# A change to a kernel

A Trainium2 kernel in raw Bass. Each change is traced through the code before it is run; then its result is given, and at the end why.

## The inputs

From the reference program:

~~~python
D_MODEL = 1024
BATCH = 1
SEQ = 256
DEPTH = 1
A_HEADS = 8
A_HEAD_DIM = 64
A_WIDTH = A_HEADS * A_HEAD_DIM
DILATED_PATTERNS = ((128, 1), (512, 4), (2048, 16))
BAND_BLOCK = 128
REL_BUCKETS = 32
REL_MAX_DIST = 2048
M_HEADS = 8
M_NOPE = 64
M_ROPE = 32
M_V = 64
M_Q_LORA = 768
M_KV_LORA = 256
M_WIDTH = M_HEADS * M_V
ROPE_THETA = 10000.0
Q_BLOCK = 128
D_FF = -(-8 * D_MODEL // (3 * 256)) * 256
N_MOD = 6
EPS = 1e-6
NEG_INF = -1e30
IN_SIZES = (3 * A_WIDTH, M_Q_LORA, M_KV_LORA, M_ROPE, D_MODEL, D_MODEL)
IN_WIDTH = 3 * A_WIDTH + M_Q_LORA + M_KV_LORA + M_ROPE + 2 * D_MODEL
IN_SPLIT_POINTS = (3 * A_WIDTH,
                   3 * A_WIDTH + M_Q_LORA,
                   3 * A_WIDTH + M_Q_LORA + M_KV_LORA,
                   3 * A_WIDTH + M_Q_LORA + M_KV_LORA + M_ROPE,
                   3 * A_WIDTH + M_Q_LORA + M_KV_LORA + M_ROPE + D_MODEL)
D_MIX = D_MODEL
N_GROUPS = 4
GROUP = D_MIX // N_GROUPS
HEAD_DIM = 64
LRU_CONV = 4
LRU_C = 8.0
def setup_inputs(seed=0):
    out = dict(first_inputs(seed))
    for name, value in second_inputs(seed + 1).items():
        if name != "x":
            out[name + "_2"] = value
    return out
def setup_inputs(seed=0):
    import zlib
    import numpy as np
    out = dict(_drawn_inputs(seed))
    spreads = {}
    factors = {'rel_bias': 2.682,
     'g_mix': 6.827,
     'g_q_lora': 8.0,
     'g_kv_lora': 7.329,
     'lru_b_gates_2': 8.0,
     'fox_f_bias_2': 30.888,
     'fox_qk_norm_2': 6.251,
     'nsa_qk_norm_2': 7.085,
     'nsa_gate_bias_2': 8.0,
     'out_norm_2': 3.675,
     'norm_ffn_2': 4.633,
     'rel_bias_2': 3.49}
    for name, (base, spread) in spreads.items():
        noise = np.random.default_rng([zlib.crc32(name.encode()), seed]).standard_normal(out[name].shape)
        drawn = base * np.exp(spread * noise) if base else spread * noise
        out[name] = __import__('jax').numpy.asarray(drawn.astype(out[name].dtype))
    for name, factor in factors.items():
        out[name] = (out[name] * factor).astype(out[name].dtype)
    return out
~~~

## The kernel

This version passes the check below. Parts that the changes do not touch are left out, as marked.

~~~python
import math
from contextlib import ExitStack
import numpy as np
import concourse.bass as bass
from concourse import mybir
P = 128
SEQ = 256
TT = SEQ // P
D = 1024
KC = D // P
A_HEADS, HD = 8, 64
AW = A_HEADS * HD
Q_LORA, KV_LORA, ROPE = 768, 256, 32
HALF = ROPE // 2
MH, NOPE, MV = 8, 64, 64
MQ = NOPE + ROPE
D_FF = -(-8 * D // (3 * 256)) * 256
FC = D_FF // P
GROUP = D // 4
FOX_HEADS = NSA_HEADS = GROUP // HD
CMP_LEN, CMP_STRIDE = 32, 16
NCMP = (SEQ - CMP_LEN) // CMP_STRIDE + 1
# ... lines 23 to 41 left out
TOKW = GROUP + 2 * HD + FOX_HEADS + 3 * NSA_HEADS
# ... lines 43 to 50 left out
RAW = 6
HL = 6
AHEAD = 4
PW = 1024
# ... lines 55 to 103 left out
def build(nc, I, out):
    f32, f32r, i32 = mybir.dt.float32, mybir.dt.float32r, mybir.dt.int32
    ALU, ACT = mybir.AluOpType, mybir.ActivationFunctionType
    mult, add, sub = ALU.mult, ALU.add, ALU.subtract
# ... lines 108 to 119 left out
    def ada_piece(q):
        a, b = PIECES[q]
        w = (b - a) * P
        kn = PW // (2 * w)
# ... lines 124 to 194 left out
    order, count = [], [0, 0]
    for split, _ in panels:
        order.append(count[split])
        count[split] += 1
    def nth(name, k=0):
        return order[at[name]] + k
    ctx = ExitStack()
    with ctx:
# ... lines 203 to 209 left out
        xT = sb("xT", [P, KC, SEQ])
        sq = sb("sq", [P, KC, SEQ])
        nrm3 = sb("nrm3", [P, SEQ])[:, :]
        tot = sb("tot", [P, SEQ])
        g_cols = sb("g_cols", [P, KC, 2])
        h2 = sb("h2", [P, KC, 2, SEQ], f32r)
        h_hi, h_lo = h2[:, :, 0, :], h2[:, :, 1, :]
        mix_hi = sb("mix_hi", [P, KC, SEQ], f32r)
        mix_lo = sb("mix_lo", [P, KC, SEQ], f32r)
# ... lines 219 to 226 left out
        half1 = sb("half1", [P, P])
# ... lines 228 to 251 left out
        q_tm, k_tm = take(TT, MH, MQ), take(TT, MH, MQ)
        m_v = take(TT, MH * MV)
        kr = take(TT, 1, ROPE)
# ... lines 255 to 268 left out
        by_tok = take(TT, TOKW)
        f_v, fg = by_tok[:, :, 0:GROUP], by_tok[:, :, GROUP + P:TOKW]
        n_v = by_tok[:, :, GROUP:GROUP + P].rearrange("p t (a b) -> p t a b", b=HD)
        nqT = take(2, SEQ)
        kcvc, kcvc_x, kskw, kskw_x = (take(SEQ) for _ in range(4))
        gate2 = take(TT, 12)
        gb_row = take(12)
        xb = take(2, 16, NCMP)
# ... lines 277 to 281 left out
        hid = take(2, 16)
        kcT = take(16)
        kcq = take(16)
        v_c = take(HD, rows=16)
        w2k = take(2, HD)
        w2v = take(HD)
# ... lines 288 to 292 left out
        rinv = take(SEQ, rows=NROW)
        free = bias[:, 0:A_HEADS, :].rearrange("p a b -> p (a b)")
        yT = free[:, 0:KC * SEQ].rearrange("p (a b) -> p a b", b=SEQ)
        xc = free[:, 8 * SEQ:10 * SEQ].rearrange("p (a b) -> p a b", b=SEQ)
# ... lines 297 to 302 stand in the diff
        pos_f = col(4, 2)
        invq, invkv = col(6, 2), col(8, 2)
        nm, den, rec, mx = (small[:, 96 + 8 * i:104 + 8 * i] for i in range(4))
        ccol = small[:, 28:36]
        rms, inv = small[:, 64:66], small[:, 66:68]
        rms_two, inv_two = small[:, 68:72], small[:, 92:96]
        warm, yrms = col(74), small[:, 84:92]
        gg = small[:, 76:84]
# ... lines 311 to 313 left out
        cosT, sinT = sb("cosT", [P, TT, HALF]), sb("sinT", [P, TT, HALF])
        ps = [ctx.enter_context(nc.psum_tensor(f"ps{i}", [P, 512], f32)) for i in range(8)]
# ... lines 316 to 322 left out
        NWIDE = ps[7][:, 0:SEQ].rearrange("p (t a) -> p t a", a=P)
        NSUM = NWIDE[:, :, 0:1].rearrange("p t a -> p (t a)")
        NRM, NRM2 = ps[7][:, SEQ:512], ps[6][:, 0:SEQ]
# ... lines 326 to 328 left out
        hi_done, lo_done, panel_used = sem("hi_done"), sem("lo_done"), sem("panel_used")
        mod_step, ada_used, cmp_used = sem("mod_step"), sem("ada_used"), sem("cmp_used")
        S = {}
        def s(name):
            if name not in S:
                S[name] = sem(name)
            return S[name]
# ... lines 336 to 396 left out
        outputs, freed = [], []
        lin_freed = [0, 0]
        def output(name, k=0, free=None):
            b = len(outputs) % 2
            if free is None:
                lin_freed[b] += 1
                free = ("lin_free%d" % b, lin_freed[b])
# ... lines 404 to 406 left out
        L = {}
# ... lines 408 to 428 left out
        def lin(l, n=SEQ, a=0):
            return LIN[l % 2][:, a:a + n]
        def bank_of(f, j):
            return LIN[(L["ffn%d" % f][0] + j) % 2]
        def await_out(eng, l):
            eng.wait_ge(panel_used, outputs[l] + 1)
        def free_name(l):
            return "lin_free%d" % (l % 2)
        def vcol(name, c=0, n=1):
            return vb[:, VB[name] + c:VB[name] + c + n]
        QK2 = [("kskw", 0, kskw, "nsa_kskw"), ("nq", 0, nqT[:, 0, :], "nsa_q"), ("nq", 1, nqT[:, 1, :], "nsa_q"),
# ... lines 440 to 474 left out
        def hi_lo(m, a, n):
            return w_hi[:, m % HL, a:a + n], w_lo[:, m % HL, a:a + n]
# ... lines 477 to 501 left out
        def _(sp):
            def load(n, parts, i=0):
                if n >= RAW:
                    o = n - RAW
                    if panels[o][0]:
                        sp.wait_ge(lo_done, order[o] + 1 + i * 6)
                    else:
                        sp.wait_ge(*((mod_step, mod_count[order[o] + 1]) if order[o] < ADA_FIRST else
                                     (ada_used, order[o] + 1 - ADA_FIRST) if order[o] < ADA else
                                     (cmp_used, order[o] + 1 - ADA)))
                for a, kn, c, off, w, src in parts:
                    dst = raw[:, n % RAW, a:a + kn * c].rearrange("p (k n) -> p k n", n=c)[:, :, off:off + w]
                    sp.dma_start(dst, src).then_inc(raw_in[n % RAW], 16)
            def ffn(f):
                n0 = at["ffn%d" % f]
                def one(n, what, j, i=0):
                    kn, c, src = f_src(f, what, j)
# ... lines 519 to 546 left out
            sp.wait_ge(s("out_done"), 16 * TT)
# ... lines 548 to 550 left out
            def ahead(self, m):
                while self.next < min(m + 1 + AHEAD, NS):
                    self.part(self.next, 0)
                    self.next += 1
        @block.scalar
        def _(act):
            A = nc.scalar.activation
            line = Line(act, "act_step")
            def split_hi(m, i):
                n = index_of[m]
                act.wait_ge(raw_in[n % RAW], raw_count[n] + i * 16)
                if m >= HL:
                    act.wait_ge(panel_used, m - HL + 1 + i * 6)
                w = widths[m]
                A(w_hi[:, m % HL, 0:w], raw[:, n % RAW, 0:w], ACT.Copy).then_inc(hi_done, 1)
            split = Splitter(split_hi)
            for name in ("in_id", "in_va", "in_x"):
                for dst, src in loads[name]:
                    act.dma_start(dst, src).then_inc(s(name), 16)
# ... lines 570 to 583 left out
            def square(c, base=None):
                if base is not None:
                    act.wait_ge(s("x_ready"), base + c + 1)
                line(A(sq[:, c, :], xT[:, c, :], ACT.Square), "sq_ready")
            def root(k):
                act.wait_ge(s("ss_done"), k)
# ... lines 590 to 592 left out
            def high(k, c, shift=None):
                act.wait_ge(s("h_ready"), 8 * k + c + 1)
# ... lines 595 to 598 left out
            def highs(k, shift=None):
                for c in range(KC):
                    high(k, c, shift)
# ... lines 602 to 619 left out
            def latent_high(n):
                c = LAT_ORDER[n]
                act.wait_ge(panel_used, nth("lat%d" % (KC - 1)) + 1)
# ... lines 623 to 629 left out
            await_out(act, l)
            line(A(krT, lin(l)[0:ROPE, :], ACT.Copy), free_name(l))
            for c, l in enumerate(L["aq"] + L["ak"]):
                split.ahead(outputs[l])
                await_out(act, l)
# ... lines 635 to 652 left out
            for t, l in enumerate(L["av"]):
                await_out(act, l)
# ... lines 655 to 662 left out
            act.wait_ge(panel_used, nth("uq", 5) + 1)
            for b in range(4):
                t, q = b // 2, b % 2
                line(A(q_tm[:, t, 4 * q:4 * q + 4, :].rearrange("p a b -> p (a b)"), ps[b][:, 0:384], ACT.Copy,
                       scale=invq[:, t:t + 1]), "q_copied")
# ... lines 668 to 670 left out
            act.wait_ge(panel_used, nth("ukv", 1) + 1)
            for b in range(4):
# ... lines 673 to 676 left out
                line(A(m_v[:, t, 256 * q:256 * q + 256].rearrange("p (h c) -> p h c", c=MV), v[:, :, NOPE:], ACT.Copy,
                       scale=invkv[:, t:t + 1]), "v_copied")
# ... lines 679 to 701 left out
            def gate_copy(c):
                l = L["gate"][c]
                await_out(act, l)
# ... lines 705 to 758 left out
            def ffn(f):
                m0 = nth("ffn%d" % f)
                assert split.next == m0 + AHEAD, (split.next, m0)
                def hidden(j, i, more):
# ... lines 763 to 765 left out
                    act.wait_ge(panel_used, m0 + f_pos("g", j) + 1 + i * 6)
# ... lines 767 to 774 left out
                    act.wait_ge(panel_used, m0 + f_pos("u", j) + 1 + i * 6)
                    line(A(u_part[:, j % 2, :], UP[j % 2][:, SEQ:512], ACT.Copy), "u_part")
                    act.wait_ge(s("hf_done"), J + 1 + i * 2)
                    if j >= 2:
                        act.wait_ge(panel_used, m0 + f_pos("d", j - 2) + 1 + i * 6)
                    line(A(g_hi[:, j % 2, :], hf[:, j % 2, :], ACT.Copy), "g_hi")
# ... lines 781 to 790 left out
                    line.skip(name, 2 * (ITER - 1))
                split.next = e + 3 * FC - 4
                more = [m for m in range(split.next, split.next + 3) if m < NS]
                hidden(FC - 1, 0, more)
                split.next += len(more)
# ... lines 796 to 808 stand in the diff
                split.ahead(outputs[l])
                await_out(act, l)
                line(A(sq[:, q, :], lin(l), ACT.Square), "qk_sq")
                line(A(dst, lin(l), ACT.Copy), free_name(l))
            def fill(q):
                l = L["fill"][q]
# ... lines 815 to 830 stand in the diff
            line(A(cf[:, 1, :], cf[:, 1, :], ACT.Exp, scale=-1.0))
            line.settle()
            line(A(cf[:, 1, :], cf[:, 1, :], ACT.Ln, bias=ones[0:FOX_HEADS, 0:1]), "f_log")
            latent(5)
            latent(6)
            fill(0)
            act.wait_ge(s("qk_ss"), 1)
            line(A(rinv, ps[0][0:NROW, 0:SEQ], ACT.Sqrt, scale=1.0 / HD, bias=eps_c[0:NROW]), "qk_rms")
            fill(1)
# ... lines 840 to 851 stand in the diff
            for q in range(4):
                l = L["lru"][q // 2]
                act.wait_ge(s("lru_mm"), 2 * (q // 2) + 2)
                line(A((ra, ia)[q // 2][:, q % 2, :], lin(l, SEQ, SEQ * (q % 2)), ACT.Sigmoid,
# ... lines 856 to 858 left out
            for c in range(2):
                line(A(yT[:, c, :], ra[:, c, :], ACT.Tanh, scale=spt[7][:, c:c + 1]), "lru_tanh")
            for c in range(2):
                line(A(ra[:, c, :], ra[:, c, :], ACT.Exp, scale=spt[6][:, c:c + 1]), "lru_a")
            def y_square(n):
                for x in range(2):
                    line(A(sq[:, Y_SQ[n] + x, :], yT[:, Y_ROWS[2 * n] + x, :], ACT.Square), "y_sq")
            def y_root(n):
                act.wait_ge(s("y_ss"), n + 1)
                line(A(yrms[:, 2 * n:2 * n + 2], YSUM[:, 2 * n:2 * n + 2], ACT.Sqrt, scale=1.0 / GROUP, bias=eps_c), "y_rms")
            def y_high(n):
                for x in range(2):
                    c = Y_ROWS[2 * n] + x
                    act.wait_ge(s("y_ready"), 2 * n + x + 1)
                    line(A(mix_hi[:, c, :], yT[:, c, :], ACT.Copy), "y_hi")
            for g in PAIRS[0]:
                exps(g)
            fill(EARLY)
# ... lines 877 to 923 left out
            for n, c in enumerate(X_ORDER):
                act.wait_ge(s("x_ready"), 24 + n + 1)
# ... lines 926 to 934 left out
        def _(dve):
            V = nc.vector
            line = Line(dve, "dve_step")
            stt = V.scalar_tensor_tensor
            def split_lo(m, i):
                n, w = index_of[m], widths[m]
                dve.wait_ge(hi_done, m + 1 + i * 6)
                V.tensor_tensor(w_lo[:, m % HL, 0:w], raw[:, n % RAW, 0:w], w_hi[:, m % HL, 0:w].bitcast(f32),
                                sub).then_inc(lo_done, 1)
# ... lines 944 to 954 left out
            def total(c, k):
                if c >= 1:
                    dve.wait_ge(s("sq_ready"), 8 * (k - 1) + c + 1)
# ... lines 958 to 975 left out
            def mod_part(m):
# ... lines 977 to 980 left out
                for j in range(kn):
                    k = k0 + j
                    src, dst = raw[:, n % RAW, j * w:(j + 1) * w], mod_acc[:, q % 2, k % 2, 0:w]
# ... lines 984 to 996 left out
            def scaled(c):
                line.settle()
                line(stt(out=sq[:, c, :], in0=xT[:, c, :], scalar=gs[:, 0, c:c + 1], in1=NRM, op0=mult, op1=mult), "h_ready")
            def low0(c):
                dve.wait_ge(s("h_hi"), c + 1)
# ... lines 1002 to 1030 left out
            for q, ms in enumerate(mods_of):
# ... lines 1032 to 1034 left out
                if q == 1:
                    dve.wait_ge(s("x_copied"), 4)
                    dve.wait_ge(s("inv_ready"), 1)
# ... lines 1038 to 1049 left out
            def normed(k, gain, shift=None):
                def low(c):
                    dve.wait_ge(s("h_hi"), 8 * k + c + 1)
                    hi = h_hi[:, c, :].bitcast(f32)
                    if shift is None:
                        line(V.tensor_tensor(h_lo[:, c, :], sq[:, c, :], hi, sub), "h_lo")
                    else:
                        line(stt(out=h_lo[:, c, :], in0=sq[:, c, :], scalar=mod[:, shift, c:c + 1], in1=hi,
                                 op0=add, op1=sub), "h_lo")
                dve.wait_ge(s("inv_ready"), k + 1)
                for c in range(KC):
                    line(stt(out=sq[:, c, :], in0=xT[:, c, :], scalar=gain[:, c:c + 1], in1=NRM, op0=mult,
                             op1=mult), "h_ready")
                    if c >= 2:
                        low(c - 2)
                low(KC - 2)
                low(KC - 1)
# ... lines 1067 to 1071 left out
            line(V.tensor_scalar(g_cols[:, :, 1:2], g_cols[:, :, 1:2], EPS, None, add), "g_cols_ready")
# ... lines 1073 to 1085 left out
            dve.wait_ge(panel_used, nth("ukv", 1) + 1)
# ... lines 1087 to 1155 left out
            for i, (what, c) in enumerate(STEPS):
                if i >= 1:
                    split.ahead(nth("%s%d" % (what, c)))
                if what == "up":
                    l = L["up"][c]
                    await_out(dve, l)
# ... lines 1162 to 1171 left out
            for c in range(KC):
                if c == KC - 2:
                    dve.wait_ge(panel_used, nth("wo%d" % (KC - 1)) + 1)
                elif c % 2 == 0:
                    dve.wait_ge(s("wo_done"), c // 2 + 1)
                line(stt(out=xT[:, c, :], in0=ps[c // 2][:, SEQ * (c % 2):SEQ * (c % 2) + SEQ], scalar=mod[:, 2, c:c + 1],
                         in1=xT[:, c, :], op0=mult, op1=add), "x_ready")
            inverse(1)
            normed(1, gs[:, 1, :], 3)
# ... lines 1181 to 1197 left out
            line(stt(out=acc_, in0=acc_, scalar=2.0, in1=s_, op0=mult, op1=mult))
            line.settle()
            line(V.tensor_scalar(t_, vcol("lru_lambda_2", 0, 2), -1.0, 0.0, mult, ALU.max))
            line.settle()
            line(V.tensor_tensor(acc_, acc_, t_, add))
# ... lines 1203 to 1208 stand in the diff
                    J = FC * f + j
                    if f == 1 and j == 0:
                        dve.wait_ge(s("rms3_ready"), 1)
                        line(V.reciprocal(inv, rms), "inv3_col")
                    for m in more[:1]:
# ... lines 1214 to 1236 left out
                    line(V.tensor_tensor(g_lo[:, j % 2, :], hf[:, j % 2, :], g_hi[:, j % 2, :].bitcast(f32), sub), "g_lo")
                    for m in more[2:]:
                        split_lo(m, i)
                assert split.next == m0 + AHEAD
# ... lines 1241 to 1253 left out
                for c in range(KC):
                    if c % 2 == 0 and c < KC - 2:
                        dve.wait_ge(s("down_done"), 3 * f + c // 2 + 1)
                    elif c == KC - 2:
                        dve.wait_ge(panel_used, m0 + 3 * FC)
                    acc = ps[c // 2][:, SEQ * (c % 2):SEQ * (c % 2) + SEQ]
# ... lines 1260 to 1271 stand in the diff
                line(stt(out=xT[:, c, :], in0=xT[:, c, :], scalar=vcol("g_final", c), in1=NRM2, op0=mult,
                         op1=mult), "x_ready")
            dve.wait_ge(s("pads"), 1)
            def conv(dst, src, taps, name, first, c, tell=None):
                for k in range(taps):
                    tap = vcol(name, 2 * k + c)
                    x = src[:, c, k:k + SEQ]
                    if k == 0:
                        line(V.tensor_scalar(dst, x, tap, None, mult) if first is None
                             else V.tensor_scalar(dst, x, tap, first, mult, add))
                    else:
                        line(stt(out=dst, in0=x, scalar=tap, in1=dst, op0=mult, op1=add),
                             tell if k == taps - 1 else None)
                    line.settle()
            def lru_conv(c):
                l = L["fill"][c]
                dve.wait_ge(s(free_name(l)), freed[l][1])
                conv(xc[:, c, :], lx, 4, "lru_conv_w_2", vcol("lru_conv_b_2", c), c, "xc_ready")
            split.ahead(nth("fq", 0))
# ... lines 1291 to 1294 left out
            line(stt(out=cf[:, 1, :], in0=cf[:, 0, :], scalar=-1.0, in1=cf[:, 0, :], op0=mult, op1=ALU.max), "f_abs")
            line(V.tensor_scalar(cf[:, 0, :], cf[:, 0, :], 0.0, None, ALU.min))
            line.settle()
            line(V.tensor_tensor(gate2, fg[:, :, 4:16], gb_row.unsqueeze(1).to_broadcast([P, TT, 12]), add), "gate_sum")
            split.ahead(nth("fk", 1))
# ... lines 1300 to 1321 left out
            for n, q in enumerate(FAC):
                _, _, dst, gain = QK2[q]
# ... lines 1324 to 1352 left out
            for x, (a, b) in enumerate(PAIRS):
# ... lines 1354 to 1379 left out
                if x in (5, 6):
                    c = x - 5
                    l = L["fill"][6 + c]
                    dve.wait_ge(s(free_name(l)), freed[l][1])
# ... lines 1384 to 1391 left out
            for c in range(2):
                l = L["fill"][8 + c]
                dve.wait_ge(s(free_name(l)), freed[l][1])
                line(V.tensor_tensor(yT[:, 2 + c, :], s_b[:, c, :], s_c[:, c, :], mult),
                     None if c == 0 else "yb_ready")
            dve.wait_ge(s("lru_sqrt"), 1)
            line(V.tensor_tensor(ia, ia, yT[:, 0:2, :], mult))
# ... lines 1399 to 1404 left out
            line(V.tensor_tensor(yT[:, 0:2, :], xc, lg, mult), "ya_ready")
# ... lines 1406 to 1415 left out
            y_inverse(3)
            split.ahead(nth("wout", 4))
            y_scaled(3)
            y_low(3)
# ... lines 1420 to 1426 stand in the diff
                if n == KC - 2:
                    dve.wait_ge(panel_used, nth("wout", KC - 1) + 1)
                elif n % 2 == 0:
                    dve.wait_ge(s("wout_done"), n // 2 + 1)
                line(V.tensor_tensor(xT[:, c, :], ACC2[c // 2][:, SEQ * (c % 2):SEQ * (c % 2) + SEQ], xT[:, c, :], add),
                     "x_ready")
# ... lines 1433 to 1440 left out
        def _(pool):
            G = nc.gpsimd
            line = Line(pool, "pool_step")
            def rotate(x, h, tell=None):
                a, b = x[:, :, :, 0:HALF], x[:, :, :, HALF:ROPE]
                t = [r[:, :, 0:h, :] for r in rt]
                co = cosT[:, :, :].unsqueeze(2).to_broadcast([P, TT, h, HALF])
                si = sinT[:, :, :].unsqueeze(2).to_broadcast([P, TT, h, HALF])
                for dst, x_, y_ in ((t[0], a, co), (t[1], b, si), (t[2], a, si), (t[3], b, co)):
                    line(G.tensor_tensor(dst, x_, y_, mult))
                line.settle()
                line(G.tensor_tensor(a, t[0], t[1], sub))
                line(G.tensor_tensor(b, t[2], t[3], add), tell)
                line.settle()
            for name in ("in_rel", "in_pos", "in_vb", "in_mask"):
                for dst, src in loads[name]:
                    pool.dma_start(dst, src).then_inc(s(name), 16)
            pool.wait_ge(s("trig_ready"), 1)
# ... lines 1459 to 1465 stand in the diff
                pool.wait_ge(s(free_name(l)), freed[l][1])
                line(G.tensor_tensor(sq[:, c, :], gates[:, c, :], gates[:, 8 + c, :], add), "merged")
                pool.wait_ge(s("m_hi"), c + 1)
                line(G.tensor_tensor(h_lo[:, c, :], sq[:, c, :], h_hi[:, c, :].bitcast(f32), sub), "m_lo")
            line(G.memset(lw, 0.0))
            line(G.memset(lx[:, :, 0:3], 0.0))
            line(G.memset(sx[:, :, 0:2], 0.0), "pads")
            line.settle()
            for name, group in loads2.items():
# ... lines 1475 to 1481 stand in the diff
            for kv, lower, upper in ((0, kcvc, kcvc_x), (1, kcvc_x, kcvc)):
                for e, x in ((0, lower), (1, upper)):
                    r = slice(HD * e, HD * e + HD)
                    x16 = x[r, :].rearrange("p (n s) -> p s n", s=CMP_STRIDE)
                    for n in range(CMP_LEN // CMP_STRIDE):
                        k0 = VB["pos"] + 16 * kv + 8 * n
                        pos = vb[r, k0:k0 + 8].unsqueeze(2).to_broadcast([HD, 8, NCMP])
                        last = kv == 1 and e == 1 and n == 1
                        line(G.tensor_tensor(xb[r, kv, 8 * n:8 * n + 8, :], x16[:, e:CMP_STRIDE:2, n:n + NCMP], pos, add),
                             "xb_ready" if last else None)
            pool.wait_ge(s("qk_ready"), 1)
            for a in (0, HD):
                pool.dma_start(kskw_x[a:a + HD, :], kskw[HD - a:2 * HD - a, :]).then_inc(s("kskw_x_in"), 16)
        @block.tensor
        def _(pe):
            T = nc.tensor
            line = Line(pe, "pe_step")
            def product(dst, stat, mov, start, stop, shared=False):
                kw = {"skip_group_check": True} if shared else {}
                T.matmul(dst, stat[0], mov[0], start=start, stop=False, **kw)
                T.matmul(dst, stat[0], mov[1], start=False, stop=False, **kw)
                return T.matmul(dst, stat[1], mov[0], start=False, stop=stop, **kw)
            def hx(c):
                return h_hi[:, c, :], h_lo[:, c, :]
            def mxp(c):
                return mix_hi[:, c, :], mix_lo[:, c, :]
            def await_split(m, i=0):
                pe.wait_ge(lo_done, m + 1 + i * 6)
            def await_bank(l):
# ... lines 1511 to 1532 stand in the diff
                    ins.then_inc(panel_used, 1)
            def ada_sum(g):
                pe.wait_ge(ada_used, KC * (g + 1) - ADA_FIRST)
                for c in range(KC):
# ... lines 1537 to 1554 left out
            def lat_panel(k):
                m = nth("lat%d" % k)
                await_split(m)
                pe.wait_ge(s("h_lo"), k + 1)
                for n in range(KC):
                    ins = product(lat(n), hi_lo(m, n * P, P), hx(k), k == 0 and n % 2 == 0, k == KC - 1, shared=True)
                ins.then_inc(panel_used, 1)
# ... lines 1562 to 1567 left out
            def by_token(dst, src):
                for t in range(TT):
                    ins = T.matmul(dst[:, t:t + 1], src[:, t * P:(t + 1) * P], ones[:, 0:1], start=True, stop=True)
                return ins
            def sums(k):
                if k in (1, 3):
                    for c in range(KC):
# ... lines 1575 to 1588 stand in the diff
                    ins = by_token(NSUM, tot)
                line(ins, "ss_done")
            def spread(dst, v):
                for t in range(TT):
                    ins = T.matmul(dst[:, t * P:(t + 1) * P], v[:, t:t + 1].to_broadcast([P, P]), ident[:, :],
                                   start=True, stop=True)
                return ins
            def keep_awake(bank, n):
                for _ in range(n):
                    T.matmul(bank[:, 0:SEQ], ident[:, :], ones[:, :], start=True, stop=True)
            def factor(k):
                if k == 2:
                    pe.wait_ge(s("inv_two_col"), 1)
                    line(spread(NRM, inv_two[:, 2:4]), "inv_ready")
                    line(spread(NRM2, inv_two[:, 0:2]), "nrm2_ready")
                else:
                    pe.wait_ge(s("inv_col"), k + 1 if k < 2 else k)
                    line(spread(NRM, inv), "inv_ready")
            pe.wait_ge(s("const_ready"), 1)
            mod_sums(0)
            factor(0)
# ... lines 1610 to 1617 left out
            for q in range(1, len(PIECES)):
# ... lines 1619 to 1621 left out
                if q <= 2:
                    keep_awake(ps[6], 2)
            lat_panel(KC - 1)
            m, l = nth("kr"), L["kr"][0]
            await_split(m)
            await_bank(l)
            for k in range(KC):
                ins = product(lin(l)[0:ROPE, :], hi_lo(m, k * ROPE, ROPE), hx(k), k == 0, k == KC - 1)
            ins.then_inc(panel_used, 1)
            for l in L["aq"] + L["ak"]:
                chunk_out(l, hx)
                if l == L["aq"][0]:
                    l0, l1 = L["kr"][0], L["krt"][0]
                    pe.wait_ge(s(free_name(l0)), freed[l0][1])
                    await_bank(l1)
# ... lines 1637 to 1643 stand in the diff
                for t in range(TT):
                    for c in range(c0, c1):
                        ins = T.matmul(ps[7][:, 2 * q + t:2 * q + t + WIDE], sq[:, c, t * P:(t + 1) * P], ones[:, 0:WIDE],
                                       start=(c == c0), stop=(c == c1 - 1))
            line(ins, "lat_ss")
            pe.wait_ge(s("lat_lo"), 8)
            for name, kn, n, c0 in (("uq", 6, 384, 0), ("ukv", 2, 512, 6)):
                for k in range(kn):
                    m = nth(name, k)
                    await_split(m)
                    if name == "ukv" and k == 0:
                        pe.wait_ge(s("lat_rms"), 2)
                        for l in L["av"]:
                            pe.wait_ge(s(free_name(l)), freed[l][1])
                    for b in range(4):
                        t, q = b // 2, b % 2
                        ins = product((ps[b] if name == "uq" else KV_ACC[b])[:, 0:n], [v[:, t * P:(t + 1) * P] for v in mxp(c0 + k)],
                                      hi_lo(m, q * n, n), k == 0, k == kn - 1)
                    ins.then_inc(panel_used, 1)
            def up_half(c, x, ks):
                m, l = nth("up%d" % c), L["up"][c]
                for k in ks:
                    ins = product(lin(l, SEQ, SEQ * x), hi_lo(m, (4 * x + k) * P, P), mxp(4 * x + k), k == 0, k == 3)
                return ins
            def qk_turn(h):
                if h >= 1:
                    pe.wait_ge(s("qk_copied"), h)
                for x, src in enumerate((q_tm, k_tm)):
# ... lines 1672 to 1708 left out
            def gather(g):
# ... lines 1710 to 1716 left out
                dst = o_region(o)
                first = kind in "AMFS"
                if kind == "C":
                    ins = T.matmul(dst, v_c[0:NCMP, :], ptb[0:NCMP, g % 2, 0:SEQ], start=False, stop=True,
                                   skip_group_check=True)
                else:
# ... lines 1723 to 1726 left out
                    ins = T.matmul(dst[:, P:SEQ], v(1), ptb[:, g % 2, SEQ:FW], start=False, stop=True,
                                   skip_group_check=True)
# ... lines 1729 to 1765 left out
            for c in range(LAG):
                await_split(nth("up%d" % c))
                await_bank(L["up"][c])
# ... lines 1769 to 1775 left out
            for c in range(LAG):
                up_half(c, 1, range(3, 4)).then_inc(panel_used, 1)
            for what, c in STEPS[LAG:]:
                m = nth("%s%d" % (what, c))
                await_split(m)
                if what == "up":
                    await_bank(L["up"][c])
                    up_half(c, 0, range(4))
                    ins = up_half(c, 1, range(4))
                else:
                    pe.wait_ge(s("m_lo"), c + 1)
                    for n in range(KC):
                        ins = product(ps[n // 2][:, SEQ * (n % 2):SEQ * (n % 2) + SEQ], hi_lo(m, n * P, P), hx(c),
# ... lines 1789 to 1791 left out
                ins.then_inc(panel_used, 1)
                if (what, c) == ("wo", 1):
                    ada_sum(4)
            sums(1)
            keep_awake(ps[4], 1)
            factor(1)
            ada_sum(5)
            def ffn(f):
                m0 = nth("ffn%d" % f)
                def gate_up_first():
# ... lines 1802 to 1808 stand in the diff
                                     stop=False, skip_group_check=True)
                            ins = T.matmul(bank[:, 0:SEQ], lo, h_hi[:, k, :], start=False, stop=(n == KC - 1),
                                           skip_group_check=True)
                            if n == KC - 1:
                                ins.then_inc(panel_used, 1)
                        if f == 1:
                            sums3(n, k)
                def gate_up(j, i=0, middle=None):
                    J = FC * f + j
                    for what, bank, freed_by in (("g", bank_of(f, j), "g_sum"), ("u", UP[j % 2], "u_sum")):
                        m = m0 + f_pos(what, j)
                        await_split(m, i)
                        if j >= 2:
                            pe.wait_ge(s(freed_by), J - 1 + i * 2)
                        for k in range(KC):
                            if middle is not None and what == "g" and k == KC // 2:
                                middle()
                            hi, lo = hi_lo(m, k * P, P)
                            T.matmul(bank[:, :], hi, h2[:, k, :, :].rearrange("p a b -> p (a b)"), start=(k == 0),
                                     stop=False, skip_group_check=True)
                            ins = T.matmul(bank[:, 0:SEQ], lo, h_hi[:, k, :], start=False, stop=(k == KC - 1),
                                           skip_group_check=True)
                        ins.then_inc(panel_used, 1)
                def down(j, i=0):
                    J = FC * f + j
                    m = m0 + f_pos("d", j)
                    await_split(m, i)
                    pe.wait_ge(s("g_lo"), J + 1 + i * 2)
                    for c in range(KC):
                        ins = product(ps[c // 2][:, SEQ * (c % 2):SEQ * (c % 2) + SEQ], hi_lo(m, c * P, P),
# ... lines 1839 to 1842 left out
                    ins.then_inc(panel_used, 1)
                gate_up_first()
                for j in (1, 2):
                    gate_up(j, middle=factor3 if f == 1 and j == 1 else None)
                    down(j - 1)
                with pe.Fori(0, ITER) as i:
                    for j in (3, 4):
                        gate_up(j, i)
                        down(j - 1, i)
                gate_up(FC - 1)
# ... lines 1853 to 1867 stand in the diff
                ins = T.transpose(ps[6][0:FOX_HEADS, t * P:(t + 1) * P], fg[:, t, 0:FOX_HEADS], ident[:, :])
            line(ins, "f_t")
            for l in (L["fq"][1], *L["fk"], L["fill"][0]):
                chunk_out(l, hx)
            arrived(pe, "in_heads")
            for q in range(7):
                pe.wait_ge(s("qk_sq"), q + 1)
                a = NROW - 2 - 2 * q
                ins = T.matmul(ps[0][0:NROW, 0:SEQ], heads[:, a:a + NROW], sq[:, q, :], start=(q == 0), stop=(q == 6))
            line(ins, "qk_ss")
            chunk_out(L["fill"][1], hx)
            pe.wait_ge(s("c_ready"), 1)
            arrived(pe, "in_b2")
            for t in range(TT):
# ... lines 1882 to 1888 left out
            for kv in range(2):
                for half in range(2):
# ... lines 1891 to 1893 left out
                    for k in range(8):
                        last = T.matmul(ps[7][:, P * kv:P * kv + 8 * NCMP].rearrange("p (r n) -> p r n", n=NCMP),
                                        raw[:, n % RAW, k * P:(k + 1) * P],
                                        xb[:, kv, 8 * half + k, :].unsqueeze(1).to_broadcast([P, 8, NCMP]),
# ... lines 1898 to 1900 left out
            for n, q in enumerate(FAC):
                if n == 2:
                    pe.wait_ge(s("dec_ready"), 4)
                if n >= 4:
                    pe.wait_ge(s("qk_ready"), n - 3)
# ... lines 1906 to 1913 stand in the diff
                g, c = q // 2, q % 2
                l = L["lru"][g]
                if c == 0:
# ... lines 1917 to 1923 stand in the diff
                    pe.wait_ge(s("y_rms"), n)
                    pe.wait_ge(s("y_ready"), 2)
                line(by_token(YSUM[:, 2 * n:2 * n + 2], sq[:, Y_SQ[n], :]), "y_ss")
            def y_spread(n):
                pe.wait_ge(s("y_inv"), n + 1)
                line(spread(Y_FAC[n], yrms[:, 2 * n:2 * n + 2]), "y_fac")
            def wout_panel(n, middle=None):
                m, k = nth("wout", n), Y_ROWS[n]
                await_split(m)
                pe.wait_ge(s("y_lo"), n + 1)
                if n == 0:
                    for l in L["fill"][8:10]:
                        pe.wait_ge(s(free_name(l)), freed[l][1])
                for c in range(KC):
                    if c == KC // 2 and middle is not None:
                        y_spread(middle)
                    ins = product(ACC2[c // 2][:, SEQ * (c % 2):SEQ * (c % 2) + SEQ], hi_lo(m, c * P, P), mxp(k),
                                  n == 0 and c % 2 == 0, False, shared=True)
                ins.then_inc(panel_used, 1)
            def wout_last():
                for n in (KC - 2, KC - 1):
                    await_split(nth("wout", n))
                pe.wait_ge(s("y_lo"), KC)
                for x in range(0, KC, 2):
                    for n in (KC - 2, KC - 1):
                        for c in X_ORDER[x:x + 2]:
                            ins = product(ACC2[c // 2][:, SEQ * (c % 2):SEQ * (c % 2) + SEQ], hi_lo(nth("wout", n), c * P, P),
                                          mxp(Y_ROWS[n]), False, n == KC - 1, shared=True)
                        if x == KC - 2:
                            ins.then_inc(panel_used, 1)
# ... lines 1954 to 1990 left out
            def sums3(n, c):
                pe.wait_ge(s("sq_ready"), SQ3 + n + 1)
# ... lines 1993 to 2000 left out
            pe.wait_ge(s("x_ready"), 24 + 2)
            ffn(1)
            for b in range(4):
                for q in range(4):
                    c = 4 * (b % 2) + q
                    pe.wait_ge(s("x_ready"), 32 + max(c + 1, 2 * b + 2))
# ... lines 2007 to 2030 left out
~~~

## The check

Each version is built for the chip and then run in the instruction-level simulator with its race detector on. The run must end, and the outputs must be finite and agree with the reference within bounds. A version can fail by a data race, a semaphore race, a deadlock, NaN or inf, wrong values, a read of memory that it has not written, or a refusal by the build. The simulator fills memory that was never written with NaN and refuses most reads of bytes that still belong to an earlier tile. The race detector takes semaphore waits and drains, with what follows from them, as order. Queue order serves between TensorE's matmuls and transposes, except in the row-tile case below; on another engine it does not order a compute instruction's write after an earlier compute instruction's read, whatever the distance. It also counts as data races, when nothing orders them, two engines on one PSUM bank and 32-partition quadrant, reads included; two matmuls from different row tiles of one tiling mode into one bank and quadrant; and two Pool instructions in which different Q7 cores both read or both write the same 16 partitions, the cores being counted from each operand's start partition. A wait on an engine's compute instruction covers its earlier compute instructions. Most reads of SBUF or PSUM bytes last written under another tensor's name are refused, padding included.

## Change 1, to the kernel above

~~~diff
--- before.py
+++ after.py
@@ -297,6 +297,8 @@
         ra = free[:, 10 * SEQ:12 * SEQ].rearrange("p (a b) -> p a b", b=SEQ)
         ia = crow[:, 0:2, :]
         rows14 = free[0:NROW, 4 * SEQ:4 * SEQ + NROW * HD]
+        def whole(c):
+            return yT[:, c, :] if c < 4 else free[:, (c + 4) * SEQ:(c + 5) * SEQ]
         def col(c, n=1, rows=P):
             return small[0:rows, c:c + n]
         eps_c, hpi_c, eps2_c = col(0), col(1), col(2)
@@ -796,13 +798,23 @@
             ffn(0)
             prepare_root()
             for c in range(KC):
-                square(c, 8)
+                act.wait_ge(s("x_ready"), 8 + c + 1)
+                line(A(mix_hi[:, c, :], xT[:, c, :], ACT.Copy, scale=gg[:, c:c + 1]), "h_hi")
+                square(c)
+            split.ahead(nth("tok", 1) - AHEAD)
             act.wait_ge(s("ss_done"), 2)
             for a, bias_of in ((1, eps2_c), (0, eps_c)):
                 line(A(rms_two[:, 2 * a:2 * a + 2], NWIDE[:, :, a:a + 1].rearrange("p t a -> p (t a)"), ACT.Sqrt,
                        scale=1.0 / D, bias=bias_of), "rms_two_ready")
-            highs(2)
-            act.wait_ge(s("h_lo"), 24)
+            def normal_high(c):
+                act.wait_ge(s("h_ready"), 16 + c + 1)
+                line(A(h_hi[:, c, :], whole(c), ACT.Copy), "h_hi")
+            def copied(l, dst):
+                await_out(act, l)
+                line(A(dst, lin(l), ACT.Copy), free_name(l))
+            def latent_square(q):
+                act.wait_ge(s("scaled"), q + 2)
+                line(A(sq[:, q, :], QK2[q][2], ACT.Square), "qk_sq")
             def latent(q):
                 name, c, dst, _ = QK2[q]
                 l = L[name][c]
@@ -815,16 +827,22 @@
                 split.ahead(outputs[l])
                 await_out(act, l)
                 line(A(FILL_TO[q], lin(l), ACT.Copy), free_name(l))
-            l = L["kcvc"][0]
-            split.ahead(outputs[l])
-            await_out(act, l)
-            line(A(kcvc, lin(l), ACT.Copy), free_name(l))
-            for q in range(3):
-                latent(q)
+            copied(L["kcvc"][0], kcvc)
+            copied(L["kskw"][0], kskw)
+            split.ahead(nth("tok", 2) - AHEAD)
+            copied(L["nq"][0], nqT[:, 0, :])
+            for c in range(4):
+                normal_high(c)
+            split.ahead(nth("tok", 3) - AHEAD)
+            copied(L["nq"][1], nqT[:, 1, :])
+            for c in range(4, KC):
+                normal_high(c)
             split.ahead(nth("tok", 3))
             for t, l in enumerate(L["tok"]):
                 await_out(act, l)
-                line(A(by_tok[:, t, :], lin(l, TOKW), ACT.Copy), free_name(l))
+                line(A(by_tok[:, t, :], lin(l, TOKW), ACT.Copy, scale=inv_two[:, 2 + t:3 + t]), free_name(l))
+            for q in range(3):
+                latent_square(q)
             latent(3)
             latent(4)
             act.wait_ge(s("f_abs"), 1)
@@ -840,12 +858,12 @@
             act.wait_ge(cmp_used, 4)
             line(A(hid[:, :, 0:NCMP], ps[7][:, 0:2 * P].rearrange("p (a b) -> p a b", b=P)[:, :, 0:NCMP],
                    ACT.Gelu_apprx_tanh), "hid_ready")
-            act.wait_ge(s("kc_mm"), 1)
+            act.wait_ge(s("cmp_mm"), 1)
             line(A(kcT[:, 0:NCMP], ps[7][:, 288:288 + NCMP], ACT.Copy))
             line(A(kcq[:, 0:NCMP], ps[7][:, 288:288 + NCMP], ACT.Square), "kc_sq")
-            act.wait_ge(s("vc_mm"), 1)
+            act.wait_ge(s("cmp_mm"), 2)
             line(A(v_c[0:NCMP, :], ps[6][0:NCMP, 64:64 + HD], ACT.Copy), "vc_ready")
-            act.wait_ge(s("kc_ss"), 1)
+            act.wait_ge(s("cmp_mm"), 3)
             line(A(kcq[:, 0:NCMP], ps[7][:, 304:304 + NCMP], ACT.Sqrt, scale=1.0 / HD, bias=eps_c), "kc_rms")
             act.wait_ge(s("gate_sum"), 1)
             line(A(gate2, gate2, ACT.Sigmoid), "gate2_ready")
@@ -1203,6 +1221,13 @@
             line.settle()
             line(V.tensor_scalar(spt[7], acc_, 8.0, None, mult))
             line(V.tensor_scalar(spt[6], acc_, -8.0, None, mult), "lru_c")
+            def raw_low(c):
+                dve.wait_ge(s("h_hi"), 16 + c + 1)
+                line(stt(out=mix_lo[:, c, :], in0=xT[:, c, :], scalar=gg[:, c:c + 1], in1=mix_hi[:, c, :].bitcast(f32),
+                         op0=mult, op1=sub), "h_lo")
+            def normal_low(c):
+                dve.wait_ge(s("h_hi"), 24 + c + 1)
+                line(V.tensor_tensor(h_lo[:, c, :], whole(c), h_hi[:, c, :].bitcast(f32), sub), "h_lo")
             def ffn(f):
                 m0 = nth("ffn%d" % f)
                 def hidden(j, i, more):
@@ -1260,12 +1285,29 @@
                     if f == 0:
                         line(stt(out=xT[:, c, :], in0=acc, scalar=mod[:, 5, c:c + 1], in1=xT[:, c, :], op0=mult,
                                  op1=add), "x_ready")
+                        if c >= 1:
+                            raw_low(c - 1)
                     else:
                         line(V.tensor_tensor(xT[:, c, :], acc, xT[:, c, :], add), "x_ready")
             ffn(0)
+            raw_low(KC - 1)
+            split.ahead(nth("tok", 1) - AHEAD)
             dve.wait_ge(s("rms_two_ready"), 2)
             line(V.reciprocal(inv_two, rms_two), "inv_two_col")
-            normed(2, gg)
+            dve.wait_ge(s("inv_ready"), 3)
+            for c in range(KC):
+                line(stt(out=whole(c), in0=xT[:, c, :], scalar=gg[:, c:c + 1], in1=NRM, op0=mult,
+                         op1=mult), "h_ready")
+                if c >= 2:
+                    normal_low(c - 2)
+                if c == 4:
+                    split.ahead(nth("tok", 2) - AHEAD)
+            normal_low(KC - 2)
+            normal_low(KC - 1)
+            split.ahead(nth("tok", 3))
+            for l, dst in ((L["kcvc"][0], kcvc), (L["kskw"][0], kskw), (L["nq"][0], nqT[:, 0, :]), (L["nq"][1], nqT[:, 1, :])):
+                dve.wait_ge(s(free_name(l)), freed[l][1])
+                line(V.tensor_tensor(dst, dst, NRM, mult), "scaled")
             dve.wait_ge(s("nrm2_ready"), 1)
             for c in range(KC):
                 dve.wait_ge(s("h_ready"), 24)
@@ -1420,7 +1462,7 @@
             split.ahead(nth("wout", 5))
             def low3(n):
                 c = X_ORDER[n]
-                dve.wait_ge(s("h_hi"), 24 + n + 1)
+                dve.wait_ge(s("h_hi"), 32 + n + 1)
                 line(stt(out=h_lo[:, c, :], in0=xT[:, c, :], scalar=vcol("norm_ffn_2", c),
                          in1=h_hi[:, c, :].bitcast(f32), op0=mult, op1=sub), "h_lo")
             for n, c in enumerate(X_ORDER):
@@ -1459,7 +1501,7 @@
             l = L["krt"][0]
             pool.wait_ge(s(free_name(l)), freed[l][1])
             rotate(kr, 1)
-            line(G.tensor_copy(k_tm[:, :, :, NOPE:MQ], kr.to_broadcast([P, TT, MH, ROPE])), "rope_k")
+            line(G.tensor_copy(k_tm[:, :, :, NOPE:MQ], kr.to_broadcast([P, TT, MH, ROPE])))
             pool.wait_ge(s("q_copied"), 4)
             rotate(q_tm[:, :, :, NOPE:MQ], MH, "rope_q")
             for c, l in enumerate(L["up"]):
@@ -1475,7 +1517,7 @@
                 for dst, src in group:
                     pool.dma_start(dst, src).then_inc(s(name), 16)
             l = L["kcvc"][0]
-            pool.wait_ge(s(free_name(l)), freed[l][1])
+            pool.wait_ge(s("scaled"), 1)
             for a in (0, HD):
                 pool.dma_start(kcvc_x[a:a + HD, :], kcvc[HD - a:2 * HD - a, :]).then_inc(s("kcvc_x_in"), 16)
             pool.wait_ge(s("kcvc_x_in"), 32)
@@ -1511,22 +1553,24 @@
                 if l >= 2:
                     name, v = freed[l - 2]
                     pe.wait_ge(s(name), v)
-            def chunk_out(l, act, fresh=None, order=range(KC)):
+            def chunk_out(l, act, fresh=None, order=range(KC), middle=None):
                 m = outputs[l]
                 await_split(m)
                 await_bank(l)
                 for n, k in enumerate(order):
                     if fresh is not None:
                         pe.wait_ge(s(fresh[0]), fresh[1] + n + 1)
+                    if middle is not None and n == KC // 2:
+                        middle()
                     ins = product(lin(l), hi_lo(m, k * P, P), act(k), n == 0, n == KC - 1)
                 ins.then_inc(panel_used, 1)
-            def tokens_out(ls, ms, kn, n):
+            def tokens_out(ls, ms, kn, n, act):
                 for l in ls:
                     await_bank(l)
                 for x, m in enumerate(ms):
                     await_split(m)
                     for k in range(kn):
-                        a = hx(x * kn + k)
+                        a = act(x * kn + k)
                         for t, l in enumerate(ls):
                             ins = product(lin(l, n), [v[:, t * P:(t + 1) * P] for v in a], hi_lo(m, k * n, n),
                                           x == 0 and k == 0, x == len(ms) - 1 and k == kn - 1)
@@ -1575,14 +1619,6 @@
                         pe.wait_ge(s("sq_ready"), 8 * (k - 1) + c + 1)
                         for t in range(TT):
                             ins = T.matmul(NWIDE[:, t, :], sq[:, c, t * P:(t + 1) * P], ones[:, 0:P],
-                                           start=(c == 0 and t == 0), stop=(c == KC - 1), skip_group_check=True)
-                elif k == 2:
-                    pe.wait_ge(s("g_cols_ready"), 1)
-                    for c in range(KC):
-                        pe.wait_ge(s("sq_ready"), 8 * (k - 1) + c + 1)
-                        for t in range(TT):
-                            ins = T.matmul(NWIDE[:, t, :].rearrange("p (r a) -> p r a", a=2), sq[:, c, t * P:(t + 1) * P],
-                                           g_cols[:, c, :].unsqueeze(1).to_broadcast([P, P // 2, 2]),
                                            start=(c == 0 and t == 0), stop=(c == KC - 1), skip_group_check=True)
                 else:
                     pe.wait_ge(s("tot_ready"), 1)
@@ -1637,7 +1673,7 @@
                     for t in range(TT):
                         ins = T.transpose(lin(l1, ROPE, ROPE * t), krT[:, t * P:(t + 1) * P], ident[0:ROPE, 0:ROPE])
                     line(ins, "kr_t")
-            tokens_out(L["av"], [nth("av", k) for k in range(4)], 2, AW)
+            tokens_out(L["av"], [nth("av", k) for k in range(4)], 2, AW, hx)
             pe.wait_ge(s("lat_sq"), 8)
             pe.wait_ge(s("vb_ready"), 1)
             for q, (c0, c1) in enumerate(((0, 6), (6, 8))):
@@ -1802,7 +1838,7 @@
                     for what in "gu":
                         await_split(m0 + f_pos(what, 0))
                     for n, k in enumerate(X_ORDER if f == 1 else range(KC)):
-                        pe.wait_ge(s("h_lo"), 8 + 16 * f + n + 1)
+                        pe.wait_ge(s("h_lo"), 8 + 24 * f + n + 1)
                         for what, bank in (("g", bank_of(f, 0)), ("u", UP[0])):
                             hi, lo = hi_lo(m0 + f_pos(what, 0), k * P, P)
                             T.matmul(bank[:, :], hi, h2[:, k, :, :].rearrange("p a b -> p (a b)"), start=(n == 0),
@@ -1853,15 +1889,26 @@
                 down(FC - 2)
                 down(FC - 1)
             ffn(0)
-            sums(2)
-            keep_awake(ps[4], 1)
-            factor(2)
-            keep_awake(ps[4], 1)
-            first = L["kcvc"][0]
-            for l in L["kcvc"] + L["kskw"] + L["nq"]:
-                chunk_out(l, hx, fresh=("h_lo", 16) if l == first else None)
-            tokens_out(L["tok"], [nth("tok", k) for k in range(4)], 2, TOKW)
-            chunk_out(L["fq"][0], hx)
+            pe.wait_ge(s("g_cols_ready"), 1)
+            for l in (L["kcvc"][0], L["kskw"][0]):
+                await_split(outputs[l])
+                await_bank(l)
+            for c in range(KC):
+                pe.wait_ge(s("h_lo"), 16 + c + 1)
+                for l in (L["kcvc"][0], L["kskw"][0]):
+                    ins = product(lin(l), hi_lo(outputs[l], c * P, P), mxp(c), c == 0, c == KC - 1)
+                    if c == KC - 1:
+                        ins.then_inc(panel_used, 1)
+                pe.wait_ge(s("sq_ready"), 8 + c + 1)
+                for t in range(TT):
+                    ins = T.matmul(NWIDE[:, t, :].rearrange("p (r a) -> p r a", a=2), sq[:, c, t * P:(t + 1) * P],
+                                   g_cols[:, c, :].unsqueeze(1).to_broadcast([P, P // 2, 2]),
+                                   start=(c == 0 and t == 0), stop=(c == KC - 1), skip_group_check=True)
+            line(ins, "ss_done")
+            chunk_out(L["nq"][0], mxp, middle=lambda: factor(2))
+            chunk_out(L["nq"][1], mxp)
+            tokens_out(L["tok"], [nth("tok", k) for k in range(4)], 2, TOKW, mxp)
+            chunk_out(L["fq"][0], hx, fresh=("h_lo", 24))
             for l in L["tok"]:
                 pe.wait_ge(s(free_name(l)), freed[l][1])
             for t in range(TT):
@@ -1906,8 +1953,8 @@
                 line(T.matmul(ps[n % 4][:, 0:SEQ], rows14[:, q * P:(q + 1) * P], rinv, start=True, stop=True), "qk_fac")
             pe.wait_ge(s("hid_ready"), 1)
             line(T.matmul(ps[7][:, 288:288 + NCMP], w2k.rearrange("p a b -> p (a b)"), hid[:, 0, 0:NCMP],
-                          start=True, stop=True), "kc_mm")
-            line(T.matmul(ps[6][0:NCMP, 64:64 + HD], hid[:, 1, 0:NCMP], w2v, start=True, stop=True), "vc_mm")
+                          start=True, stop=True), "cmp_mm")
+            line(T.matmul(ps[6][0:NCMP, 64:64 + HD], hid[:, 1, 0:NCMP], w2v, start=True, stop=True), "cmp_mm")
             arrived(pe, "in_lw")
             pe.wait_ge(s("xc_ready"), 2)
             for q in range(4):
@@ -1917,7 +1964,7 @@
                     await_bank(l)
                 line(T.matmul(lin(l, SEQ, SEQ * c), lw[:, g, c, :], xc[:, c, :], start=True, stop=True), "lru_mm")
             pe.wait_ge(s("kc_sq"), 1)
-            line(T.matmul(ps[7][:, 304:304 + NCMP], half1[:, :], kcq[:, 0:NCMP], start=True, stop=True), "kc_ss")
+            line(T.matmul(ps[7][:, 304:304 + NCMP], half1[:, :], kcq[:, 0:NCMP], start=True, stop=True), "cmp_mm")
             def y_sums(n):
                 pe.wait_ge(s("y_tot"), n + 1)
                 if n >= 1:
~~~

### Trace

1. The diff, hunk by hunk.
- `whole(c)`: eight 256-column rows in `free`, at 0..3 and 8..11 times SEQ.
- ACT after `ffn(0)`: writes `mix_hi` raw (`h_hi`), squares, splits; `highs(2)` and the `h_lo` 24 wait go; new `normal_high`, `copied`, `latent_square`.
- ACT token part: copies `kcvc`, `kskw`, `nqT`; `by_tok` is scaled by `inv_two`.
- ACT compression: `cmp_mm` 1, 2, 3 replace three names.
- DVE: `raw_low`, `normal_low`, moved splits, scaling by NRM (`scaled`), then the NRM2 loop.
- `low3` waits 32+n+1. Pool: `rope_k` tell dropped, kcvc waits on `scaled`.
- PE: `middle` and `act` arguments; `sums(2)` inlined; ffn wait 8+24f; raw products from `mxp`; `fq0` waits `h_lo` 24; `cmp_mm`.

2. Rows of `whole`. c=0 gives column 0, c=3 gives 768..1023, c=4 gives 2048, c=7 gives 2816..3071. `rows14` starts at 1024; `ra` already ends at 3072. Is a later writer too early? `xc` (8..9) is written by DVE after `normal_low` has waited for `h_hi` 32, so ACT's reads are finished. `ra` and the tanh into `yT` come from ACT behind its `lru_mm` waits, and `xc_ready` and `lru_mm` follow the DVE reads, which waited for `h_hi` 32. No overlap shows.

3. Counts. `h_hi`: 16 after the two earlier norms, 17..24 raw, 25..32 normal, 33.. for `low3`. `h_lo`: 16, raw 24, normal 32; ffn(1) waits 8+24+n+1 = 33.., ffn(0) still 9... `fq0` waits 25..32. `h_ready` stays 24 at the end. `scaled`: kcvc 1, kskw 2, nq0 3, nq1 4; `latent_square(q)` waits q+2 = 2, 3, 4, which fits QK2 order. All agree.

4. `cmp_mm`: kc, vc and the kc sum are incremented by PE matmuls in program order. The Trainium skill's page on TensorE says matmuls complete in program order, so values 1, 2, 3 each have one meaning.

5. Arithmetic. `factor(2)` spreads `inv_two[:, 2:4]` into NRM. `kcvc`, `kskw` and `nqT` are raw products times NRM; `by_tok[:, t]` uses column 2+t as the per-token scale. `whole(c)` is x·gg·NRM. ACT reads `inv_two` after `h_ready` 24, which follows the reciprocal on DVE. Values hold.

6. Deadlock check. Panels run kcvc, kskw, nq0, nq1, tok0..3, fq0; the order is fixed by PE's `panel_used` increments. `ahead(m)` splits through m+4, so `ahead(nth("tok",1)-AHEAD)` reaches tok1, and HL=6 makes it wait for a panel before kcvc. tok2 waits for kcvc used, which needs raw `h_lo` 24 and `sq_ready` 16, both issued earlier. DVE at c=2 needs `normal_high(0)`, behind `copied(nq0)`; PE supplies nq0 after `factor(2)`, whose `inv_two_col` is earlier on DVE. At c=6, `normal_low(4)` needs ACT past `copied(nq1)`; nq1 needs only split panels and free banks. `ahead(nth("tok",3))` reaches tok3+4 = m; m-6 is tok1, whose split is done and whose banks wait for nq0 and nq1 to be freed. No cycle.

7. PSUM bank 7: NWIDE writes wait `sq_ready` 9.., issued by ACT after its ffn reads; factor(2) waits `inv_two_col`, which follows ACT's NWIDE reads through `rms_two_ready` 2. DVE's NRM reads come after `inv_ready` 3. Next, does a PE write to ps[7] follow closely? The compression matmuls need `xb`, hence `kcvc_x_in` and later panels; the printed lines raise no conflict here.

8. PSUM bank 6: `NRM2 = ps[6][:, 0:SEQ]`. DVE reads it in the loop after `dve.wait_ge(s("nrm2_ready"), 1)`, with `in1=NRM2`, for eight channels. PE next writes that bank at `T.transpose(ps[6][0:FOX_HEADS, t * P:(t + 1) * P], ...)`, columns 0..255, quadrant 0: the same bytes. What puts the transposes after the DVE reads?
- Before the change, DVE's `split.ahead(nth("fq", 0))` stood after the NRM2 loop and no printed split stood between `ffn(0)` and it, so the later tok panels or fq0 got their `lo_done` after the reads. PE's `await_split` then covered them.
- Now `split.ahead(nth("tok", 3))` stands before the `scaled` lines and the NRM2 loop. It splits through tok3+4, which includes fq0 = tok3+1. So `await_split` of fq0 is met before any NRM2 read.

9. Remaining PE waits before the transposes: `h_lo` 25..32, all by `normal_low`, ahead of the loop; `await_bank` of fq0, which is a tok copy's free; both tok frees. ACT's tok copies wait for `panel_used` only, and `latent_square` with its `scaled` waits stands after them. ACT's splits wait `raw_in` and `panel_used`; SP's loads behind them wait for `lo_done` of panels split earlier. None follows an NRM2 read. The diff shows the lines from the tok frees to `for t in range(TT):` in full, with no other wait. `x_ready` is not waited for there.

10. Consequence: PE may write ps[6] while DVE reads NRM2. The Trainium skill's PSUM page says two engines on one bank and quadrant at once is a collision, so order is required, and none exists.

11. Remaining: `mix_hi`/`mix_lo` were last read by `up` products long before; later `y_high` follows the tok panels. `sq` rows 0..2 are rewritten by ACT after `ss_done` 2, and DVE no longer reads them for this norm. Pool's `scaled` 1 follows the kcvc multiply. These close.

12. Weighing: counts, values and progress hold. The one fault is the lost order between DVE's NRM2 reads and PE's transposes in bank 6, absent on every schedule. The forecast is a data race.

Verdict before the run: it fails with a data race (chance of passing: 8 in 100).

### Result

The version failed with a data race.

~~~text
PsumBankConflict: PSUM bank conflict (core 0): PE WRITE(ps6) and the earlier DVE READ(ps6) both use PSUM bank 6, partitions 0-31, and nothing orders them: the earlier instruction is DVE instruction #614 and engine PE is only synchronized with DVE instructions through #599.
Prior Instruction I-2763 : DVE TensorScalarPtr wait:S[h_ready]>=24 out=[dt.float32@xT_set+1792:[[2048, 128], [1, 256]]] in=[dt.float32@xT_set+1792:[[2048, 128], [1, 256]], dt.float32@vb_set+15:[[107, 128], [1, 1]], dt.float32@ps6_set:[[512, 128], [1, 256]]] op0=AluOpType.mult reverse0=False op1=AluOpType.mult reverse1=False apply_transpose=False is_tensor_scalar_addr=False is_scalar_tensor_tensor=True is_tensor_tensor_scan=False negate_second_output=False  update:S[x_ready]++1
Current Instruction I-5966 :  PE Matmult wait:S[lin_free1]>=21 out=[dt.float32@ps6_set:[[512, 4], [1, 128]]] in=[dt.float32@ident_set:[[128, 128], [1, 128]], dt.float32@arena_set+2432:[[12780, 128], [1, 4]]] start_tensor_calc=True stop_tensor_calc=True is_transpose=True tile_size=(128, 32) tile_position=(0, 0) 
~~~

## Trying a fix

Steps 8 to 10 found this. DVE #614, on `xT` offset 1792, is channel 7's `NRM2` read; PE's knowledge ends at #599 when its `lin_free1` 21 wait releases the `ps[6]` transposes. A repair must supply one PE wait for `x_ready` 24 there, leaving the moved split alone.

~~~diff
--- before.py
+++ after.py
@@ -1910,4 +1910,5 @@
             tokens_out(L["tok"], [nth("tok", k) for k in range(4)], 2, TOKW, mxp)
             chunk_out(L["fq"][0], hx, fresh=("h_lo", 24))
+            pe.wait_ge(s("x_ready"), 24)
             for l in L["tok"]:
                 pe.wait_ge(s(free_name(l)), freed[l][1])
~~~

The two residual adds leave `x_ready` at 16, and the `NRM2` loop brings it to 24, so the wait covers all eight reads. DVE reaches that loop on splits through tok1's use, the copies and `nrm2_ready`, all supplied by PE earlier, so no cycle appears. Bank 7's `NRM` reads are covered by `qk_sq` before the compression matmuls. The remaining risk is a second fault in left-out lines, such as reuse of the `free` rows. Chance of passing: 86 in 100.

The patched version passed the check.

The pass confirms that waiting for `x_ready` 24 orders the `NRM2` reads before the transposes, and the check found no second fault; the patched version was not run on a chip. The patch cures the fault and keeps the whole change. "A repair must supply one PE wait for `x_ready` 24 there" is too strong: the DVE split of `fq` 0 moved back behind the loop would also order them. Nor does PE supply the copies that DVE waits for: ACT makes them, from products that PE issues before the new wait. The patch gives up overlap, since the products of `fq` 1 queue behind the wait though they need no `NRM2` read.

## Why change 1 failed

The deciding rule is the check's, and the Trainium skill's PSUM page gives its ground: two engines on one bank and quadrant must be ordered, and a collision raises an error. In the passing kernel these reads were protected through PE's `await_split`, met by splits that DVE made after the loop. A chip could also have its factors overwritten during the reads. Not run on one.

The trace in hindsight. The forecast before the run was right, by the real cause. Steps 8 and 9 decided it, and both hold. The recounts hold too: `h_lo` 33 for `ffn(1)`, `scaled` 2, 3, 4, and the split through tok 3 + 4. One detail of step 6 is false: `kcvc`'s `panel_used` increment stands before the wait for `sq_ready` 16, so it needs `sq_ready` only through 15. The deadlock conclusion is unaffected. Steps 7 and 11 close thinly: for bank 7's next writers step 7 names `kcvc_x_in` and, without saying which, later panels; `kcvc_x_in` through `scaled` 1 follows only the first of the four multiplies by `NRM`. The other three are covered by PE's earlier `qk_sq` waits, since `latent_square` waits for `scaled` 2 to 4. Step 11 quotes no wait for the later reuse of `mix_hi`. The patched version keeps those lines, so its pass settles in the simulator the count, value, deadlock and bank 7 doubts.

To carry over. When an engine's signalling instructions, such as these weight splits, are moved ahead of its PSUM accesses, check whether another engine's wait on them was the only thing ordering that engine's next access to the same bank and quadrant, and count whether any remaining wait still follows the last of those accesses.
